# A change to a kernel

A Trainium2 kernel in raw Bass. Each change is traced through the code before it is run; then its result is given, and at the end why.

## The inputs

From the reference program:

~~~python
D_MODEL = 1024
BATCH = 1
SEQ = 512
DEPTH = 1
DEC_BATCH = 8
DEC_SEQ = 1
PAST_LEN = 4096
PAGE_SIZE = 128
HEAD_DIM = 64
NSA_HEADS = 8
NSA_KV_HEADS = 2
NSA_GROUP = NSA_HEADS // NSA_KV_HEADS
NSA_WIDTH = NSA_HEADS * HEAD_DIM
CMP_BLOCK = 32
CMP_STRIDE = 16
CMP_UNITS = CMP_BLOCK // CMP_STRIDE
SEL_BLOCK = 64
N_SELECT = 16
WINDOW = 512
DIFF_HEADS = 8
DIFF_QK_DIM = 32
DIFF_V_DIM = 2 * DIFF_QK_DIM
DIFF_WIDTH = DIFF_HEADS * DIFF_V_DIM
MIX_WIDTH = NSA_WIDTH + DIFF_WIDTH
KV_COLS = 2 * NSA_KV_HEADS * HEAD_DIM
DIFF_QK_COLS = DIFF_HEADS * 2 * DIFF_QK_DIM
PROJ_COLS = NSA_WIDTH + 3 * KV_COLS + 3 * NSA_HEADS + NSA_WIDTH + 2 * DIFF_QK_COLS + 2 * DIFF_WIDTH
ROPE_THETA = 500000.0
ROT_FRACTION = 4
Q_BLOCK = 128
NSA_Q_BLOCK = 64
NORM_EPS = 1e-6
NEG_INF = -1e30
FORCE_SCORE = 1e9
kernel_name = 'hymba_nsa_diffattn_decode_step'
~~~

The reference program's inputs, by name, type and shape:

~~~text
x_prompt: float32 [1, 512, 1024]
x_sample: float32 [8, 1, 1024]
cache_nsa_cmp_kv: float32 [1, 320, 128, 2, 2, 64]
cache_nsa_sel_kv: float32 [1, 320, 128, 2, 2, 64]
cache_diff_k: float32 [1, 320, 128, 8, 2, 32]
cache_diff_v: float32 [1, 320, 128, 8, 64]
state_nsa_win_kv: float32 [1, 8, 512, 2, 2, 64]
page_table: int32 [8, 32]
norm_w: float32 [1, 1024]
w_in: float32 [1, 1024, 3864]
nsa_q_norm: float32 [1, 64]
nsa_kc_norm: float32 [1, 64]
nsa_ks_norm: float32 [1, 64]
nsa_kw_norm: float32 [1, 64]
cmp_pos_k: float32 [1, 32, 64]
cmp_w1_k: float32 [1, 32, 64, 64]
cmp_w2_k: float32 [1, 64, 64]
cmp_pos_v: float32 [1, 32, 64]
cmp_w1_v: float32 [1, 32, 64, 64]
cmp_w2_v: float32 [1, 64, 64]
diff_q_norm: float32 [1, 32]
diff_k_norm: float32 [1, 32]
lambda_q1: float32 [1, 32]
lambda_k1: float32 [1, 32]
lambda_q2: float32 [1, 32]
lambda_k2: float32 [1, 32]
diff_out_norm: float32 [1, 64]
w_out: float32 [1, 1024, 1024]
~~~

## The kernel

This version passes the check below. Parts that the changes do not touch are left out, as marked.

~~~python
import numpy as np
import concourse.bass as bass
from concourse import mybir
from contextlib import ExitStack
F32 = mybir.dt.float32
I32 = mybir.dt.int32
ALU = mybir.AluOpType
ACT = mybir.ActivationFunctionType
AX = mybir.AxisListType
P = 128
D_MODEL, SEQ, DEC = 1024, 512, 8
PAST, PAGE, N_POOL = 4096, 128, 320
PAGES = PAST // PAGE
HD, NH, NKV, GRP = 64, 8, 2, 4
DH, DQ, DV = 8, 32, 64
KC = D_MODEL // P
TILES = SEQ // P
CHUNK, NCHUNK = 512, 8
COLS = CHUNK * NCHUNK
LP = 8
UNITS = PAST // 16
# ... lines 22 to 25 left out
N_TOP = 13
SP_SLOTS = 8
# ... lines 28 to 31 left out
C_QD, C_KD, C_QN = 0, 512, 1024
C_KS, C_KW, C_VS, C_VW = 1536, 1664, 1792, 1920
C_KVC, C_G, C_PAD, C_ZN, C_ZD, C_VD = 2048, 2304, 2328, 2560, 3072, 3584
N_NORM32, N_NORM64 = 32, 12
N_STAT = N_NORM32 + N_NORM64
CONST_COLS = {}
# ... lines 38 to 75 left out
    of, bg = row // 16, row % 16
# ... lines 77 to 79 left out
    add = np.where(cand < N_CAND, 2 * ((cand + 1) % 2) + (bg % 2)[:, None], 0)
# ... lines 81 to 85 left out
    at, cols = 0, []
# ... lines 87 to 91 left out
    return np.ascontiguousarray(np.concatenate(cols, axis=1))
def laid_out(x):
# ... lines 94 to 105 left out
    w_out = x["w_out"][0]
    w_out = np.concatenate([by_rgd(w_out[:512].T).T, w_out[512:]], axis=0)
# ... lines 108 to 119 left out
    pages_bg = np.repeat(np.concatenate([by_block, fixed], axis=2), NKV, axis=1).reshape(P, 11)
    dk = x["cache_diff_k"][0].reshape(n_pool, PAGE, 4, P)
    win = x["state_nsa_win_kv"][0]
# ... lines 123 to 130 stand in the diff
        "x_t": f(xs.T.reshape(KC, P, SEQ + DEC).transpose(1, 0, 2)),
        "w_in": f(w.reshape(KC, P, NCHUNK, CHUNK).transpose(2, 1, 0, 3).reshape(NCHUNK, P, KC * CHUNK)),
        "w_out": f(w_out.reshape(KC, P, D_MODEL).transpose(1, 0, 2)),
# ... lines 134 to 146 left out
def program(nc, src, dst):
    ctx = ExitStack()
    with ctx:
# ... lines 150 to 154 left out
        params = sb("params", [P, 512])
        norm_w = sb("norm_w", [P, KC + 1])
        att = sb("att", [P, 64])
# ... lines 158 to 163 left out
        bias = sb("bias", [P, 2, 2])
# ... lines 165 to 168 left out
        sample = sb("sample", [DEC, COLS])
        o_parts = sb("o_parts", [P, 3, DEC, GRP])
        o_diff = sb("o_diff", [P, 4, DEC])
# ... lines 172 to 176 left out
        proj = sb("proj", [P, TILES, COLS])
        ring = sb("ring", [P, 16384])
        wide = sb("wide", [P, 4104])
# ... lines 180 to 182 left out
        banks = ctx.enter_context(nc.psum_tensor("banks", [P, 8, 512], F32))
        xt_flat = xt[:, :, :].rearrange("p k n -> p (k n)")
        def const(name):
            at, n = CONST_COLS[name]
            return consts[:, at:at + n]
        d_weights, own_rows, own_weights = work[:, 0:64], work[:, 64:72], work[:, 72:80]
        lam_work = work[:, 80:144]
        ident = const("ident")
# ... lines 191 to 218 left out
        own = xn[:, 1024:1088].rearrange("p (j g) -> p j g", g=8)
# ... lines 220 to 240 left out
        c_max, neg_rs, eps_col, out_norm = att[:, 16:48], att[:, 48:52], att[:, 52:53], norm_w[:, KC:KC + 1]
# ... lines 242 to 246 left out
        def p_turned_d(h):
            return xt_flat[:, 1024 * h:1024 * h + 1024].rearrange("p (k n) -> p k n", k=TILES)
        def p_vc_block(r):
# ... lines 250 to 258 stand in the diff
        sel_rows = (work[:, 0:64], picked[:, 0:64])
        w_out = ring[:, 8192:16384].rearrange("p (k n) -> p k n", k=KC)
        x_again = ring[:, 0:4096].rearrange("p (t n) -> p t n", t=TILES)
        x_new_again = ring[0:DEC, 4096:5120]
        new_o_t = xt_flat[:, 0:64].rearrange("p (k n) -> p k n", k=KC)
        S = {}
        def s(name):
            if name not in S:
                S[name] = sem(name)
            return S[name]
# ... lines 269 to 276 left out
            return ap.unsqueeze(at).broadcast_to(list(ap.shape[:at]) + [n] + list(ap.shape[at:]))
        CHUNKS = NCHUNK
        FIRST_BANKS = (3, 4, 6, 7)
# ... lines 280 to 287 stand in the diff
        def turn_number(name):
            return TURNS.index(name)
        def turn_home(name):
# ... lines 291 to 294 left out
            return C_PAD - C_KVC if c == C_KVC // CHUNK else CHUNK
        def w_turn(c):
            return f"w_in{c % 2}", 16 * ((c + 1) // 2)
# ... lines 298 to 306 stand in the diff
            return 2 * (j // 4) + (0, 0, 1, 2)[j % 4]
        STEPS = {"sel_tensor": ("sel_scored", "sel_max_turned", "sel_max_back", "sel_summed", "sel_probs_turned", "sel_valued", "sel_out"),
                 "sel_vector": ("sel_placed", "sel_row_max", "sel_max_paired", "sel_max_neg", "sel_probs", "sel_probs_kept", "sel_values_kept", "sel_out_kept"),
# ... lines 310 to 315 left out
        def sel_step(n, name):
            return n * next(len(at) for at in STEPS.values() if name in at) + step(name)
        def page_dmas(eng, kind, cache, at, to, done):
            _, numbers = nc.values_load_multi_w_load_instructions(
# ... lines 320 to 324 left out
        def load_cmp(eng, kind, b, first=0, last=PAGES // 4):
# ... lines 326 to 331 left out
        def sel_ranked(eng, kind, q, first, last, done="sel_in"):
            _, blocks = nc.values_load_multi_w_load_instructions(
                ids[0:1, bass.ds(N_TOP * q + first - SEL_FIRST, last - first)], engines=[kind], min_val=0, max_val=N_POOL * 4 - 1,
                skip_runtime_bounds_check_because="the DMA checks its own address")
            for n, at in zip(range(first, last), blocks):
                eng.dma_start(sel_kv[64 * (n % 2):64 * (n % 2) + 64, q % 8, n // 2, :],
                              src["sel_cache"][bass.ds(at, 1), :, :].rearrange("o k n -> (o k) n")).then_inc(s(done), 16)
        def sel_fixed(eng, kind, b, done="sel_in"):
            halves = src["sel_cache"][:, :, :].rearrange("(a h g) k n -> a h k g n", h=2, g=2)
            for t in range(2):
                _, (at,) = nc.values_load_multi_w_load_instructions(
                    pages[0:1, bass.ds(b * PAGES + (PAGES - 1) * t, 1)], engines=[kind], min_val=0, max_val=N_POOL - 1,
                    skip_runtime_bounds_check_because="the DMA checks its own address")
# ... lines 345 to 351 stand in the diff
            def load_w(c):
                sp.dma_start(w_ring[:, c % 2, :, 0:width(c)], src["w_in"][c, :, :].rearrange("p (k n) -> p k n", k=KC)[:, :, 0:width(c)]
# ... lines 354 to 364 left out
            sp.dma_start(norm_w[:, :], src["norm_w"][:, :]).then_inc(s("norm_w_in"), 16)
# ... lines 366 to 422 left out
            for v in range(64):
                if v == 4:
                    sp.wait_ge(s("proj_ready"), 28)
                    sp.wait_ge(s("new_proj_ready"), 7)
                    for b in range(2):
                        sel_fixed(sp, mybir.EngineType.SP, b)
                    for q in range(4):
                        sel_load(q)
# ... lines 431 to 450 stand in the diff
            sp.wait_ge(s("p_dv_stored"), 16)
            sp.wait_ge(s("s_stored"), 16 * 7)
            sp.wait_ge(s("stored"), 16 * (1 + TILES + 1))
        @block.tensor
        def _(pe):
            mm, tr = nc.tensor.matmul, nc.tensor.transpose
# ... lines 457 to 524 left out
                    own = bass.AP(tensor=consts, offset=CONST_COLS["ident"][0] + 4 * g,
                                  ap=[[consts.shape[1], P], [40, 4], [1, GRP]])
# ... lines 527 to 741 left out
            def v_step(v):
                b, st = v // 8, v % 8
                pe.wait_ge(s(f"page_in{st % 4}"), 64 * (K_STEPS // 4 + 2 * b + st // 4 + 1))
                if st == 0 and b > 0:
                    pe.wait_ge(s("v_added"), b)
                for i in range(4):
                    last = mm(banks[32 * i:32 * i + 32, 7, :], probs_t[:, 4 * st + i, 32 * (b // 4):32 * (b // 4) + 32],
                              k_ring[:, st % 4, i, :], start=st == 0, stop=st == 7, tile_position=(0, 32 * i))
                last.then_inc(s("v_used"), 1)
# ... lines 751 to 776 left out
            def turn(j):
                r, tp, t, kind, n = duo(j)
# ... lines 779 to 785 left out
                for c in range(2):
                    if kind < 2 and c == 1:
                        break
                    for k in range(t + 1):
# ... lines 790 to 796 stand in the diff
                    pe.wait_ge(s("win_vector"), step("win_read"))
                if m > 0:
                    pe.wait_ge(s("pv_d_kept"), m)
                    pe.wait_ge(s("pv_n_kept"), m)
# ... lines 801 to 814 left out
                for g in range(2):
                    last = mm(banks[64 * g:64 * g + 64, 6, 256:512].rearrange("p (t n) -> p t n", t=2), p_vc_block(r)[:, 64 * g:64 * g + 64],
# ... lines 817 to 831 stand in the diff
                pe.wait_ge(s("pv_n_kept"), SEL_AT[n] // 8)
                for q in (0, 4, 1, 5, 2, 6, 3, 7):
                    last = mm(banks[32 * (q // 4):32 * (q // 4) + 32, 6, :], q_sel[:, 8 * n + q, :], sel_kv[:, q, :, 0:64],
                              start=q % 4 == 0, stop=q % 4 == 3, tile_position=(0, 32 * (q // 4)))
                last.then_inc(s("sel_tensor"), 1)
            def sel_turn_max(n):
                pe.wait_ge(s("sel_vector"), sel_step(n, "sel_row_max"))
                mm(banks[64:65, 6, 0:64], small[0:64, 0:1], ident[0:64, 0:64], start=True, stop=True,
                   tile_position=(0, 64)).then_inc(s("sel_tensor"), 1)
            def sel_turn_back(n):
                pe.wait_ge(s("sel_vector"), sel_step(n, "sel_max_paired"))
                mm(banks[64:128, 6, 64:65], sel_line[0:1, 0:64], ones[0:1, 0:1], start=True, stop=True,
                   tile_position=(0, 64)).then_inc(s("sel_tensor"), 1)
            def sel_sums(n):
                pe.wait_ge(s("sel_exps"), n + 1)
                mm(banks[64:128, 6, 72:73], const("pair")[0:64, 0:64], small[0:64, 2:3], start=True, stop=True,
                   tile_position=(0, 64)).then_inc(s("sel_tensor"), 1)
# ... lines 849 to 852 left out
                last.then_inc(s("sel_tensor"), 1)
            def sel_values(n):
# ... lines 855 to 861 left out
                last.then_inc(s("sel_tensor"), 1)
            def sel_turn_out(n):
                pe.wait_ge(s("sel_vector"), sel_step(n, "sel_values_kept"))
                for qh in range(2):
                    for g in range(2):
                        own = bass.AP(tensor=consts, offset=CONST_COLS["ident"][0] + 36 * g + 16 * qh,
# ... lines 868 to 870 left out
                last.then_inc(s("sel_tensor"), 1)
            for j in range(DUOS + 4):
                for n in range(2):
                    if j == SEL_AT[n] + 5:
# ... lines 875 to 880 stand in the diff
                        last = turn_own(win_rows, banks[:, 6, 256:288], half)
# ... lines 882 to 898 stand in the diff
                    if j == SEL_AT[n] + 1:
                        sel_turn_max(n)
                    if j == SEL_AT[n] + 2:
                        sel_turn_back(n)
                    if j == SEL_AT[n] + 3:
                        sel_sums(n)
                    if j == SEL_AT[n] + 4:
# ... lines 906 to 958 stand in the diff
            A = nc.scalar.activation
            act.wait_ge(s("x_tok_in"), 32)
# ... lines 961 to 963 left out
            A(x_new, x_new, ACT.Square, accum_out=x_rs[0:DEC, TILES:TILES + 1]).then_inc(s("x_squared"), 1)
            act.wait_ge(s("x_means"), 1)
            A(x_rs[:, :], x_rs[:, :], ACT.Sqrt).then_inc(s("x_roots"), 1)
            def keep_tile(n):
# ... lines 968 to 971 left out
                of = banks[:, FIRST_BANKS[t] if c == 0 else 3 + n % 2, 0:width(c)]
# ... lines 973 to 1123 left out
            def exps(j):
                r, tp, t, kind, n = duo(j)
# ... lines 1126 to 1132 left out
            def scale_first(j):
                r, tp, t, kind, n = duo(j)
                act.wait_ge(s("weighed"), nsa_rounds(j))
                e0 = e_slot(j, 0)[:, 0:n]
                A(e0, e0, ACT.Copy, scale=row_sum[:, j % 4, 0:1]).then_inc(s("scaled_first"), 1)
            def keep_b0(j):
                r, tp, t, kind, n = duo(j)
                act.wait_ge(s("turned_p"), j + 1)
                to = p_turned_d(0) if kind == 0 else p_turned_n[:, 2 * (kind - 2), :, :]
                A(to[:, 0:t + 1, P * (t % 2):P * (t % 2) + P], banks[:, 4, 0:n].rearrange("p (k n) -> p k n", n=P),
# ... lines 1143 to 1151 stand in the diff
                if 1 <= j < DUOS + 1 and (j - 1) % 4 >= 2:
                    scale_first(j - 1)
                if 2 <= j < DUOS + 2 and j % 4 != 3:
# ... lines 1155 to 1179 stand in the diff
            chain = Chain(dve, "vector_steps")
            L = chain.link
            def rotate(x, table, half, heads, rows, t1, t2):
# ... lines 1183 to 1189 left out
            HEADS = ((0, 16, DQ, Q_SCALE_D, ((0, 16, 0),)), (16, 16, DQ, None, ((0, 16, 32),)),
                     (32, 8, HD, Q_SCALE_N, ((0, 8, 64),)), (40, 4, HD, None, ((0, 2, 128), (2, 2, 192))))
            def heads_of(of, c):
                at, n, d, _, _ = HEADS[c]
                return of[:, c * CHUNK:c * CHUNK + n * d].rearrange("p (h d) -> p h d", d=d)
            def mean_squares(of, st, c, tmp):
                at, n, d, _, _ = HEADS[c]
# ... lines 1197 to 1270 left out
            V.tensor_reduce(small[:, 56:58], lam_work.rearrange("p (a d) -> p a d", a=2), AX.X, ALU.add).then_inc(s("lam_dots"), 1)
# ... lines 1272 to 1555 left out
            def keep_b1(j):
                r, tp, t, kind, n = duo(j)
                dve.wait_ge(s("turned_p"), j + 1)
                to = p_turned_d(1) if kind == 1 else p_turned_n[:, 2 * (kind - 2) + 1, :, :]
# ... lines 1560 to 1586 stand in the diff
                dve.wait_ge(s("sel_in"), 16 * (SEL_EARLY + SEL_SHARED * n))
                dve.wait_ge(s("sel_pool_in"), 16 * (SEL_DMAS * (n + 1) - SEL_EARLY - SEL_SHARED * n))
                dve.wait_ge(s("sel_cleared"), n + 1)
                for g in range(2):
                    to = sel_kv[64:128, :, SP_SLOTS - 1, 0].rearrange("p (b h) -> p h b", h=2)[:, g, :]
                    last = V.tensor_copy(to, k_new[64 * g:64 * g + 64, 4, 4 * n:4 * n + 4])
                last.then_inc(s("sel_vector"), 1)
            def sel_max(n):
                dve.wait_ge(s("sel_tensor"), sel_step(n, "sel_scored"))
# ... lines 1596 to 1598 left out
            def sel_pair(n):
                dve.wait_ge(s("sel_tensor"), sel_step(n, "sel_max_turned"))
# ... lines 1601 to 1606 left out
                dve.wait_ge(s("sel_tensor"), sel_step(n, "sel_max_back"))
                V.tensor_scalar(small[0:64, 1:2], banks[64:128, 6, 64:65], -1.0, None, ALU.mult).then_inc(s("sel_vector"), 1)
            def sel_scale(n):
                dve.wait_ge(s("sel_tensor"), sel_step(n, "sel_summed"))
                L(V.reciprocal(small[0:64, 3:4], banks[64:128, 6, 72:73]))
                V.tensor_scalar(p_sel, p_sel, small[0:64, 3:4], None, ALU.mult).then_inc(s("sel_vector"), 1)
            def sel_keep_probs(n):
                dve.wait_ge(s("sel_tensor"), sel_step(n, "sel_probs_turned"))
                for par in range(2):
                    of = banks[0:64, 6, :].rearrange("p (m q t r) -> p t m q r", m=SP_SLOTS, t=2, r=GRP)[:, par, :, :, :]
                    last = V.tensor_copy(p_sel_t[64 * par:64 * par + 64, :, :].rearrange("p m (q r) -> p m q r", r=GRP), of)
                last.then_inc(s("sel_vector"), 1)
            def sel_keep_values(n):
                dve.wait_ge(s("sel_tensor"), sel_step(n, "sel_valued"))
                V.tensor_copy(sel_rows[0], banks[:, 6, 128:192])
                V.tensor_copy(sel_rows[1], banks[:, 6, 192:256]).then_inc(s("sel_vector"), 1)
            def sel_keep_out(n):
                dve.wait_ge(s("sel_tensor"), sel_step(n, "sel_out"))
# ... lines 1625 to 1629 left out
            L(V.tensor_reduce(own_b, const("diag").rearrange("p (b h) -> p b h", b=4), AX.X, ALU.max))
            for j in range(DUOS + 4):
# ... lines 1632 to 1652 stand in the diff
                    if j == SEL_AT[n]:
                        sel_max(n)
# ... lines 1655 to 1661 left out
                        sel_keep_probs(n)
                    if j == SEL_AT[n] + 5:
# ... lines 1664 to 1693 stand in the diff
            L(V.tensor_tensor(d_new, d_new, out_stats.unsqueeze(2).broadcast_to([DEC, DH, DV]), ALU.mult))
# ... lines 1695 to 1721 stand in the diff
            pool.dma_start(dst["s_dk"][:, :], sample[:, C_KD:C_KD + 512]).then_inc(s("s_stored"), 16)
            for c, at in ((0, C_KS), (P, C_VS)):
                pool.dma_start(dst["s_sel"][:, c:c + P], sample[:, at:at + P]).then_inc(s("s_stored"), 16)
            for c, at in ((0, C_KW), (P, C_VW)):
                pool.dma_start(dst["s_win"][:, SEQ - 1, c:c + P], sample[:, at:at + P]).then_inc(s("s_stored"), 16)
            pool.wait_ge(s("kc_normed"), 1)
            pool.dma_start(w1_again, src["w1"][:, :, :, :, :].rearrange("p k h l e -> p (k h) (l e)")).then_inc(s("w1_again_in"), 16)
            pool.wait_ge(s("normed"), 4)
            for name, k_cols, v_cols in (("p_sel", C_KS, C_VS), ("p_win", C_KW, C_VW)):
                for c, at in ((0, k_cols), (P, v_cols)):
                    pool.dma_start(dst[name][:, c:c + P].rearrange("(t p) n -> p t n", p=P), proj[:, :, at:at + P]).then_inc(s("p_ks_stored"), 16)
            pool.wait_ge(s("proj_kept"), 20)
            pool.dma_start(dst["p_cmp"][:, :].rearrange("(t p) n -> p t n", p=P), proj[:, :, C_KVC:C_KVC + 256]).then_inc(s("p_cmp_stored"), 16)
            pool.wait_ge(s("new_proj_used"), 5)
            pool.dma_start(dst["s_cmp"][:, :], sample[:, C_KVC:C_KVC + 256]).then_inc(s("s_stored"), 16)
            pool.wait_ge(s("ranked"), 1)
            pool.wait_ge(s("cmp_tensor"), step("cmp_out"))
            pool.dma_start(win_kt, src["win_kt"][:, :, :]).then_inc(s("win_in"), 16)
            pool.wait_ge(s("win_tensor"), step("win_scored"))
            pool.dma_start(win_v, src["win_v"][:, :, :, :]).then_inc(s("win_in"), 16)
            pool.wait_ge(s("win_in"), 32)
            for b in range(DEC):
                pool.dma_start(win_v[0:1, b, 0, :], sample[b:b + 1, C_VW:C_VW + P]).then_inc(s("win_new_in"), 16)
            pool.wait_ge(s("proj_ready"), 32)
            pool.wait_ge(s("proj_kept"), 32)
            pool.dma_start(dst["p_dv"][:, :].rearrange("(t p) n -> p t n", p=P), proj[:, :, C_VD:C_VD + 512]).then_inc(s("p_dv_stored"), 16)
            pool.wait_ge(s("new_proj_used"), 8)
            pool.dma_start(dst["s_dv"][:, :], sample[:, C_VD:C_VD + 512]).then_inc(s("s_stored"), 16)
            pool.wait_ge(s("pages_in"), 16)
            pool.wait_ge(s("index_ready"), 1)
            for n in range(2):
                if n == 1:
# ... lines 1754 to 1761 stand in the diff
                pool.wait_ge(s("sel_cleared"), n + 1)
                for b in range(4):
# ... lines 1764 to 1767 left out
_OUTS = {"y_p": (SEQ, D_MODEL), "y_s": (DEC, D_MODEL), "p_cmp": (SEQ, 256), "p_sel": (SEQ, 256), "p_win": (SEQ, 256),
         "p_dk": (SEQ, 512), "p_dv": (SEQ, 512), "s_cmp": (DEC, 256), "s_sel": (DEC, 256), "s_win": (DEC, SEQ, 256),
         "s_dk": (DEC, 512), "s_dv": (DEC, 512)}
def build(nc, arrays):
    src = {k: nc.dram_tensor(f"in_{k}", a.shape, mybir.dt.from_np(a.dtype), kind="ExternalInput").ap() for k, a in arrays.items()}
    dst = {k: nc.dram_tensor(f"out_{k}", shape, F32, kind="ExternalOutput").ap() for k, shape in _OUTS.items()}
# ... lines 1774 to 1788 left out
~~~

## The check

Each version is built for the chip and then run in the instruction-level simulator with its race detector on. The run must end, and the outputs must be finite and agree with the reference within bounds. A version can fail by a data race, a semaphore race, a deadlock, NaN or inf, wrong values, a read of memory that it has not written, or a refusal by the build. The simulator fills memory that was never written with NaN and refuses most reads of bytes that still belong to an earlier tile. The race detector takes semaphore waits and drains, with what follows from them, as order. Queue order serves between TensorE's matmuls and transposes, except in the row-tile case below; on another engine it does not order a compute instruction's write after an earlier compute instruction's read, whatever the distance. It also counts as data races, when nothing orders them, two engines on one PSUM bank and 32-partition quadrant, reads included; two matmuls from different row tiles of one tiling mode into one bank and quadrant; and two Pool instructions in which different Q7 cores both read or both write the same 16 partitions, the cores being counted from each operand's start partition. A wait on an engine's compute instruction covers its earlier compute instructions. Most reads of SBUF or PSUM bytes last written under another tensor's name are refused, padding included.

## Change 1, to the kernel above

~~~diff
--- before.py
+++ after.py
@@ -123,8 +123,11 @@
     row = [x["diff_q_norm"][0], x["diff_k_norm"][0], x["nsa_q_norm"][0], x["nsa_ks_norm"][0], x["nsa_kw_norm"][0],
            x["nsa_kc_norm"][0], x["diff_out_norm"][0], x["lambda_q1"][0], x["lambda_k1"][0], x["lambda_q2"][0],
            x["lambda_k2"][0]]
+    heads = z((GRP, 32, 2, 64), np.float32)
+    heads[:, 0, 0], heads[:, 16, 1] = 1.0, 1.0
     return {
         "consts": const_table(),
+        "heads": f(heads.reshape(P, P)),
         "params": f(np.concatenate(row)[None, :]),
         "norm_w": f(np.concatenate([x["norm_w"][0].reshape(KC, P).T, np.tile(x["diff_out_norm"][0], 2)[:, None]], axis=1)),
         "x_nat": f(xs),
@@ -250,9 +253,12 @@
             return proj[:, r, C_PAD + 8:C_PAD + 8 + P]
         def z_t(k):
             return proj[:, :, C_ZN + P * k:C_ZN + P * k + P]
-        def root(r):
-            return wide[:, 512 * r:512 * r + 512]
-        v_own, own_b = xt_flat[:, 2048:2560], att[:, 53:57]
+        def squares(r):
+            return xt_flat[:, 3072 + 256 * r:3072 + 256 * r + 256]
+        def v_own(half):
+            return xt_flat[:, 2048 + 512 * half:2048 + 512 * half + 512]
+        own_b, out_scale, head_rows = att[:, 53:57], squares(0), params[:, 384:512]
+        head_cols = const("blk64")[:, 48:80]
         p_sel = q_nsa[0:64, :, :].rearrange("p b n -> p (b n)")
         p_sel_t = spread[:, :].rearrange("p (m n) -> p m n", m=SP_SLOTS)
         sel_line = work[0:1, 80:144]
@@ -280,8 +286,9 @@
         K_STEPS, K_TURN, K_LATE = 64, 6, (3, 2, 2)
         V_EARLY = 4
         DUOS, SETS = 64, 8
-        SEL_AT = (20, 52)
-        PICK_AT = (29, 61)
+        SEL_AT = (12, 36)
+        PICK_AT, NORM_AT, Y_AT = 65, 44, (52, 55, 60, 63)
+        V_NONE, V_MORE = (15, 33, 36, 39, 42, 44, 47, 50), (54, 57, 59, 62)
         TURNS = ["qd0", "qd1", "qd2", "qd3", "kc0", "kc1", "kc2", "kc3", "kd0", "kd1", "kv0", "kv1", "kd2", "kd3",
                  "qn0", "qn1", "qn2", "qn3", "ks", "kw", "z0", "z1", "z2", "z3", "z4", "z5", "z6", "z7"]
         N_TURNS = len(TURNS)
@@ -298,9 +305,20 @@
         def late_k(i):
             before = K_TURN * 6 + sum(K_LATE[n % 3] for n in range(min(i, 12)))
             return range(before, before + (K_LATE[i % 3] if i < 12 else 0))
+        def of_set(m):
+            return m % GRP, 1 - m // GRP
         def duo(j):
-            r, tp, t, kind = j // 16, (j // 8) % 2, 2 * ((j // 8) % 2) + (j % 8) // 4, j % 4
-            return r, tp, t, kind, P * (t + 1)
+            r, tp = of_set(j // 8)
+            t = 2 * tp + (j % 8) // 4
+            return r, tp, t, j % 4, P * (t + 1)
+        def spread_at(half, r):
+            n = r // 2 if half else r % 2
+            return banks[:, 4 + r % 2 if half else 6, 256 * n:256 * n + 256]
+        V_ROUNDS = [j for j in range(DUOS) for _ in range(int(j not in V_NONE) + int(j in V_MORE))]
+        def v_steps(j):
+            return [V_EARLY + n for n, at in enumerate(V_ROUNDS) if at == j]
+        def y_steps(j):
+            return [n for p, at in enumerate(Y_AT) for n in range(KC * p, KC * p + KC) if at + (n % KC) // 3 == j]
         def copies_before(j, b):
             return 3 * (j // 4) + ((0, 1, 1, 2), (0, 0, 1, 2))[b][j % 4]
         def nsa_rounds(j):
@@ -345,7 +363,8 @@
                 eng.dma_start(sel_kv[64 * t:64 * t + 64, 2 * (b % 4):2 * (b % 4) + 2, 0, :],
                               halves[bass.ds(at, 1), t, :, :, :].rearrange("o k g n -> (o k) g n")).then_inc(s(done), 16)
         SEL_FIRST, SEL_LAST = 2, 2 + N_TOP
-        SEL_DMAS, SEL_EARLY, SEL_SHARED = 4 * 2 + 8 * N_TOP, 2 * 2 + 4 * N_TOP, 2 * N_TOP
+        SEL_DMAS, SEL_EARLY, SEL_SHARED = 4 * 2 + 8 * N_TOP, 2 * 2 + 5 * N_TOP, 3 * N_TOP
+        SEL_MORE, W_OUT_AT = 25, V_EARLY + next(v for v in range(64) if v >= V_EARLY and V_ROUNDS[v - V_EARLY] > SEL_AT[1] + 4)
         block = ctx.enter_context(nc.Block())
         @block.sync
         def _(sp):
@@ -431,20 +450,29 @@
                 if v == 8:
                     sp.wait_ge(s("proj_ready"), 32)
                     sp.wait_ge(s("new_proj_ready"), NCHUNK)
+                if v == SEL_MORE:
+                    sp.wait_ge(s("sel_tensor"), sel_step(0, "sel_valued"))
+                if SEL_MORE <= v < SEL_MORE + N_TOP:
+                    n = SEL_FIRST + v - SEL_MORE
+                    sel_ranked(sp, mybir.EngineType.SP, 13, n, n + 1)
+                if v in (W_OUT_AT, W_OUT_AT + 2):
+                    c = (v - W_OUT_AT) // 2
+                    if c == 0:
+                        sp.wait_ge(s("sel_tensor"), sel_step(1, "sel_valued"))
+                    sp.dma_start(w_out[:, :, 512 * c:512 * c + 512], src["w_out"][:, :, 512 * c:512 * c + 512]).then_inc(s(f"w_out_in{c}"), 16)
                 load_v(v)
-            sp.wait_ge(s("sel_tensor"), sel_step(1, "sel_valued"))
-            sp.dma_start(w_out, src["w_out"][:, :, :]).then_inc(s("w_out_in"), 16)
             sp.wait_ge(s("v_used"), 64)
             sp.dma_start(x_again, src["x_nat"][0:SEQ, :].rearrange("(t p) n -> p t n", p=P)).then_inc(s("x_again_in"), 16)
             sp.dma_start(x_new_again, src["x_nat"][SEQ:SEQ + DEC, :]).then_inc(s("x_again_in"), 16)
             sp.dma_start(dst["s_win"][:, 0:SEQ - 1, :].rearrange("b (s k) n -> b s (k n)", s=7),
                          src["win_nat"][:, 1:SEQ, :].rearrange("b (s k) n -> b s (k n)", s=7)).then_inc(s("stored"), 16)
-            for n, t in enumerate((0, 1, 3, 2)):
+            for n, t in enumerate((2, 3, 0, 1)):
                 if n == TILES - 1:
                     sp.wait_ge(s("new_y_ready"), 1)
                     sp.dma_start(dst["y_s"][:, :], sample[:, 1024:2048]).then_inc(s("stored"), 16)
                 sp.wait_ge(s("y_ready"), n + 1)
-                sp.dma_start(dst["y_p"][t * P:(t + 1) * P, :], proj[:, t, 1024:2048]).then_inc(s("stored"), 16)
+                at = 1024 if t < 2 else C_ZN
+                sp.dma_start(dst["y_p"][t * P:(t + 1) * P, :], proj[:, t, at:at + 1024]).then_inc(s("stored"), 16)
             sp.wait_ge(s("p_dk_stored"), 16)
             sp.wait_ge(s("p_ks_stored"), 64)
             sp.wait_ge(s("p_cmp_stored"), 16)
@@ -790,7 +818,7 @@
                         last = tr(banks[:, 4 + (kind if kind < 2 else c), P * k:P * k + P], e_slot(j, c)[:, P * k:P * k + P], ident)
                 last.then_inc(s("turned_p"), 1)
             def values(m):
-                r, tp = m // 2, m % 2
+                r, tp = of_set(m)
                 pe.wait_ge(s("b0_kept"), 6 * m + 6)
                 pe.wait_ge(s("b1_kept"), 6 * m + 6)
                 if m == 0:
@@ -817,15 +845,58 @@
                               proj[:, 2 * tp:2 * tp + 2, C_KVC + P * g:C_KVC + P * g + P], start=False, stop=True,
                               tile_position=(0, 64 * g), skip_group_check=True)
                 last.then_inc(s("pv_n"), 1)
-            def pick(half):
-                pe.wait_ge(s("v_added"), 4 * half + 4)
-                pe.wait_ge(s("pv_d_kept"), 3 + 4 * half)
-                pe.wait_ge(s("pv_n_kept"), 3 + 4 * half)
-                for m in range(4):
-                    own = const("diag").rearrange("p (b m h) -> p m b h", b=4, m=4)[:, m, :, :]
-                    last = mm(banks[:, 6, 8 * m:8 * m + 8].rearrange("p (b h) -> p b h", b=4), v_own[:, P * m:P * m + P], own,
-                              start=True, stop=True)
+            def pick():
+                pe.wait_ge(s("v_added"), DEC)
+                for half in range(2):
+                    for m in range(4):
+                        own = const("diag").rearrange("p (b m h) -> p m b h", b=4, m=4)[:, m, :, :]
+                        at = 32 * half + 8 * m
+                        last = mm(banks[:, 7, at:at + 8].rearrange("p (b h) -> p b h", b=4), v_own(half)[:, P * m:P * m + P], own,
+                                  start=True, stop=True)
                 last.then_inc(s("v_picked"), 1)
+            def out_sums(half):
+                if half == 0:
+                    pe.wait_ge(s("pv_d_kept"), GRP + 1)
+                    pe.wait_ge(s("pv_n_kept"), GRP + 1)
+                pe.wait_ge(s("out_squared"), GRP * (half + 1))
+                for r in range(GRP):
+                    last = mm(banks[32 * r:32 * r + 32, 6 - half, 0:256], head_cols, squares(r), start=True, stop=True,
+                              tile_position=(0, 32 * r))
+                last.then_inc(s("out_summed"), 1)
+            def out_spread(half, pair):
+                pe.wait_ge(s("heads_in"), 16)
+                pe.wait_ge(s("out_inverse"), half + 1)
+                if half == 0 and pair == 1:
+                    pe.wait_ge(s("out_gated"), 2)
+                for r in (2 * pair, 2 * pair + 1):
+                    pe.wait_ge(s("out_spread"), GRP * half + r)
+                    mm(spread_at(half, r), head_rows[32 * r:32 * r + 32, :], out_scale[32 * r:32 * r + 32, :],
+                       start=True, stop=True, tile_position=(32 * r, 0)).then_inc(s("out_spread"), 1)
+            def out_block(t, k):
+                at = C_QN + P * k if k < 4 else C_QD + P * (k - 4)
+                return proj[:, t, at:at + P]
+            def y_step(n):
+                p, k = n // KC, n % KC
+                t, c = 2 + p % 2, p // 2
+                if n == 0:
+                    pe.wait_ge(s("out_gated"), GRP)
+                if k == 0 and p % 2 == 0:
+                    pe.wait_ge(s("pv_d_kept"), Y_AT[p] // 8)
+                    pe.wait_ge(s("pv_n_kept"), Y_AT[p] // 8)
+                    pe.wait_ge(s(f"w_out_in{c}"), 16)
+                if k == 0 and p > 0:
+                    pe.wait_ge(s("y_kept"), p)
+                last = mm(banks[:, 6, :], out_block(t, k), w_out[:, k, 512 * c:512 * c + 512], start=k == 0, stop=k == KC - 1)
+                if k == KC - 1:
+                    last.then_inc(s("y_out"), 1)
+            def turn_new_out():
+                pe.wait_ge(s("o_diff_kept"), 1)
+                for r in range(GRP):
+                    for br in range(4):
+                        of = o_parts[:, br, :, r] if br < 3 else o_diff[:, r, :]
+                        last = mm(banks[32 * br:32 * br + DEC, 7, P * r:P * r + P], of, ident, start=True, stop=True,
+                                  tile_position=(0, 32 * br))
+                last.then_inc(s("new_out_turned"), 1)
             def sel_scores(n):
                 pe.wait_ge(s("sel_vector"), sel_step(n, "sel_placed"))
                 pe.wait_ge(s("pv_d_kept"), SEL_AT[n] // 8)
@@ -875,6 +946,13 @@
                         sel_values(n)
                 if j < DUOS:
                     scores_of(j)
+                if j == NORM_AT:
+                    out_sums(0)
+                if j in (NORM_AT + 2, NORM_AT + 4):
+                    out_spread(0, (j - NORM_AT) // 2 - 1)
+                if j not in Y_AT:
+                    for n in y_steps(j):
+                        y_step(n)
                 if j == 1:
                     pe.wait_ge(s("win_vector"), step("win_rows_kept"))
                     for half in range(2):
@@ -882,17 +960,24 @@
                     last.then_inc(s("win_tensor"), 1)
                 if j >= 10 and j % 8 == 2:
                     m = j // 8 - 1
-                    if m in (3, 7):
-                        pe.wait_ge(s("o_diff_kept"), m // 4 + 1)
+                    if m == 5:
+                        pe.wait_ge(s("out_gated"), GRP)
+                    if m >= 6:
+                        pe.wait_ge(s("y_kept"), 2 * m - 10)
                     if m in (SEL_AT[0] // 8, SEL_AT[1] // 8):
                         pe.wait_ge(s("sel_vector"), sel_step(0 if m == SEL_AT[0] // 8 else 1, "sel_out_kept"))
                     values(m)
                 if 2 <= j < DUOS + 2:
                     turn(j - 2)
-                if j in PICK_AT:
-                    pick(PICK_AT.index(j))
-                if j + V_EARLY < 64:
-                    v_step(j + V_EARLY)
+                if j == PICK_AT:
+                    pick()
+                if j == PICK_AT + 2:
+                    turn_new_out()
+                for v in v_steps(j):
+                    v_step(v)
+                if j in Y_AT:
+                    for n in y_steps(j):
+                        y_step(n)
                 for n in range(2):
                     if j == SEL_AT[n]:
                         sel_scores(n)
@@ -906,53 +991,40 @@
                         sel_turn_probs(n)
                     if j == SEL_AT[n] + 5:
                         sel_turn_out(n)
+            def y_part(t, k):
+                for c in range(2):
+                    last = mm(banks[:, 2 * t + c, :], out_block(t, k), w_out[:, k, 512 * c:512 * c + 512], start=k == 0, stop=k == KC - 1)
+                return last
             pe.wait_ge(s("exps"), DUOS)
-            for br in range(3):
-                for r in range(GRP):
-                    last = tr(banks[0:DEC, br, P * r:P * r + P], o_parts[:, br, :, r], ident)
-            pe.wait_ge(s("o_diff_kept"), 2)
-            for m in range(4):
-                last = tr(banks[0:DEC, 3, P * m:P * m + P], o_diff[:, m, :], ident)
-            last.then_inc(s("new_out_turned"), 1)
+            for k in range(3):
+                y_part(0, k)
+            out_sums(1)
+            for k in range(3):
+                y_part(1, k)
             pe.wait_ge(s("pv_n_kept"), SETS)
-            for r in range(GRP):
-                pe.wait_ge(s("out_squared"), r + 1)
-                mm(banks[:, 4 + r, :], const("blk64"), root(r), start=True, stop=True).then_inc(s("out_summed"), 1)
-            def y_part(t, k, first, last_one):
-                at = C_QN + P * k if k < 4 else C_QD + P * (k - 4)
-                o = proj[:, t, at:at + P]
-                for c in range(2):
-                    last = mm(banks[:, 2 * t + c, :], o, w_out[:, k, 512 * c:512 * c + 512], start=first, stop=last_one)
-                return last
-            pe.wait_ge(s("w_out_in"), 16)
-            pe.wait_ge(s("new_out_read"), 1)
-            for t in range(2):
-                for k in range(4):
-                    y_part(t, k, k == 0, False)
+            y_part(0, 3)
+            out_spread(1, 0)
+            out_spread(1, 1)
+            y_part(1, 3)
             for k in range(4, KC):
-                pe.wait_ge(s("out_gated"), k - 3)
-                for t in range(2):
-                    last = y_part(t, k, False, k == KC - 1)
-                    if k == KC - 1:
-                        last.then_inc(s("y_summed"), 1)
+                pe.wait_ge(s("out_gated"), GRP + k - 3)
+                last = y_part(0, k)
+            last.then_inc(s("y_summed"), 1)
             pe.wait_ge(s("new_gated"), 1)
-            pe.wait_ge(s("out_roots"), GRP)
             for k in range(KC):
-                last = tr(banks[:, 4, DEC * k:DEC * k + DEC], sample[:, P * k:P * k + P], ident[0:DEC, 0:DEC])
+                last = tr(banks[:, 7, DEC * k:DEC * k + DEC], sample[:, P * k:P * k + P], ident[0:DEC, 0:DEC])
             last.then_inc(s("new_o_turned"), 1)
-            for k in range(KC):
-                last = y_part(3, k, k == 0, k == KC - 1)
-            last.then_inc(s("y_summed"), 1)
+            for k in (4, 5):
+                y_part(1, k)
             pe.wait_ge(s("new_o_kept"), 1)
-            pe.wait_ge(s("y_ready"), 1)
             for c in range(2):
                 for m in range(2):
                     for i in range(4):
-                        last = mm(banks[32 * i:32 * i + DEC, c, :], new_o_t[:, i + 4 * m, :], w_out[:, i + 4 * m, 512 * c:512 * c + 512],
+                        last = mm(banks[32 * i:32 * i + DEC, 6 + c, :], new_o_t[:, i + 4 * m, :], w_out[:, i + 4 * m, 512 * c:512 * c + 512],
                                   start=m == 0, stop=m == 1, tile_position=(0, 32 * i))
             last.then_inc(s("new_y_summed"), 1)
-            for k in range(KC):
-                last = y_part(2, k, k == 0, k == KC - 1)
+            for k in (6, 7):
+                last = y_part(1, k)
             last.then_inc(s("y_summed"), 1)
         @block.scalar
         def _(act):
@@ -1143,9 +1215,23 @@
                   ACT.Copy).then_inc(s("b0_kept"), 1)
             def keep_d(m):
                 act.wait_ge(s("pv_n"), m + 1)
-                q = C_QD + P * (m // 2)
-                A(proj[:, 2 * (m % 2):2 * (m % 2) + 2, q:q + P], banks[:, 6, 0:256].rearrange("p (t n) -> p t n", t=2),
+                r, tp = of_set(m)
+                A(proj[:, 2 * tp:2 * tp + 2, C_QD + P * r:C_QD + P * r + P], banks[:, 6, 0:256].rearrange("p (t n) -> p t n", t=2),
                   ACT.Copy).then_inc(s("pv_d_kept"), 1)
+            def square(m):
+                r, tp = of_set(m)
+                act.wait_ge(s("pv_d_kept"), m + 1)
+                if m >= GRP:
+                    act.wait_ge(s("out_spread"), GRP)
+                A(squares(r).rearrange("p (t n) -> p t n", t=2), proj[:, 2 * tp:2 * tp + 2, C_QD + P * r:C_QD + P * r + P],
+                  ACT.Square).then_inc(s("out_squared"), 1)
+            def out_roots(half):
+                act.wait_ge(s("out_summed"), half + 1)
+                A(out_scale, banks[:, 6 - half, 0:256], ACT.Sqrt, bias=eps_col, scale=1.0 / DV).then_inc(s("out_roots"), 1)
+            def keep_y(p):
+                t, c = 2 + p % 2, p // 2
+                act.wait_ge(s("y_out"), p + 1)
+                A(proj[:, t, C_ZN + 512 * c:C_ZN + 512 * c + 512], banks[:, 6, :], ACT.Copy).then_inc(s("y_kept"), 1)
             for j in range(DUOS + 4):
                 if j < DUOS:
                     exps(j)
@@ -1155,25 +1241,29 @@
                     keep_b0(j - 2)
                 if j >= 10 and j % 8 == 2:
                     keep_d(j // 8 - 1)
-                if j == 30:
+                for m in range(SETS):
+                    if j == (8 * m + 11 if m != GRP else 8 * m + 19):
+                        square(m)
+                if j == NORM_AT:
+                    out_roots(0)
+                if j - 2 in Y_AT:
+                    keep_y(Y_AT.index(j - 2))
+                for n in range(2 * j, min(2 * j + 2, N_TOP)):
+                    sel_ranked(act, mybir.EngineType.Activation, 7, SEL_FIRST + n, SEL_FIRST + n + 1)
+                if j == SEL_AT[0] + 6:
                     act.wait_ge(s("sel_tensor"), sel_step(0, "sel_valued"))
-                if 30 <= j < 43:
-                    for n in range(2 * (j - 30), 2 * (j - 29)):
+                if SEL_AT[0] + 6 <= j < SEL_AT[0] + 19:
+                    for n in range(2 * (j - SEL_AT[0] - 6), 2 * (j - SEL_AT[0] - 5)):
                         sel_ranked(act, mybir.EngineType.Activation, 14 + n // N_TOP, SEL_FIRST + n % N_TOP, SEL_FIRST + n % N_TOP + 1)
                 for n in range(2):
                     if j == SEL_AT[n] + 2:
                         act.wait_ge(s("sel_vector"), sel_step(n, "sel_max_neg"))
                         A(p_sel, banks[0:64, 6, :], ACT.Exp, bias=small[0:64, 1:2], accum_out=small[0:64, 2:3]).then_inc(s("sel_exps"), 1)
-            act.wait_ge(s("pv_d_kept"), SETS)
-            for r in range(GRP):
-                A(root(r).rearrange("p (t n) -> p t n", t=TILES), proj[:, :, C_QD + P * r:C_QD + P * r + P], ACT.Square).then_inc(s("out_squared"), 1)
-            for r in range(GRP):
-                act.wait_ge(s("out_summed"), r + 1)
-                A(root(r), banks[:, 4 + r, :], ACT.Sqrt, bias=eps_col, scale=1.0 / DV).then_inc(s("out_roots"), 1)
+            out_roots(1)
             act.wait_ge(s("new_out_means"), 1)
             A(out_stats, out_stats, ACT.Sqrt).then_inc(s("new_out_roots"), 1)
             act.wait_ge(s("new_o_turned"), 1)
-            A(new_o_t, banks[:, 4, 0:DEC * KC].rearrange("p (k n) -> p k n", k=KC), ACT.Copy).then_inc(s("new_o_kept"), 1)
+            A(new_o_t, banks[:, 7, 0:DEC * KC].rearrange("p (k n) -> p k n", k=KC), ACT.Copy).then_inc(s("new_o_kept"), 1)
         @block.vector
         def _(dve):
             V = nc.vector
@@ -1560,27 +1650,36 @@
                 V.tensor_copy(to[:, 0:t + 1, P * (t % 2):P * (t % 2) + P], banks[:, 5, 0:n].rearrange("p (k n) -> p k n", n=P)
                               ).then_inc(s("b1_kept"), 1)
             def keep_n(m):
-                r, tp = m // 2, m % 2
+                r, tp = of_set(m)
                 dve.wait_ge(s("pv_d_kept"), m + 1)
                 V.tensor_tensor(proj[:, 2 * tp:2 * tp + 2, C_QN + P * r:C_QN + P * r + P],
                                 banks[:, 6, 256:512].rearrange("p (t n) -> p t n", t=2), z_t(r)[:, 2 * tp:2 * tp + 2, :],
                                 ALU.mult).then_inc(s("pv_n_kept"), 1)
             def add_v(b):
                 dve.wait_ge(s("v_used"), 8 * b + 8)
-                own = own_b[:, b % 4:b % 4 + 1]
-                if b == 4:
-                    dve.wait_ge(s("v_picked"), 1)
+                own, to = own_b[:, b % 4:b % 4 + 1], v_own(b // 4)
                 if b % 4 == 0:
-                    V.tensor_scalar(v_own, banks[:, 7, :], own, None, ALU.mult).then_inc(s("v_added"), 1)
+                    V.tensor_scalar(to, banks[:, 7, :], own, None, ALU.mult).then_inc(s("v_added"), 1)
                 else:
                     dve.wait_ge(s("v_added"), b)
-                    V.scalar_tensor_tensor(v_own, banks[:, 7, :], own, v_own, ALU.mult, ALU.add).then_inc(s("v_added"), 1)
-            def keep_v(half):
-                dve.wait_ge(s("v_picked"), half + 1)
-                for h in range(2):
-                    last = V.tensor_copy(o_diff[64 * h:64 * h + 64, :, 4 * half:4 * half + 4],
-                                         banks[64 * h:64 * h + 64, 6, 0:32].rearrange("p (m b h) -> p h m b", m=4, b=4)[:, h, :, :])
+                    V.scalar_tensor_tensor(to, banks[:, 7, :], own, to, ALU.mult, ALU.add).then_inc(s("v_added"), 1)
+            def keep_v():
+                dve.wait_ge(s("v_picked"), 1)
+                for half in range(2):
+                    for h in range(2):
+                        of = banks[64 * h:64 * h + 64, 7, 32 * half:32 * half + 32].rearrange("p (m b h) -> p h m b", m=4, b=4)
+                        last = V.tensor_copy(o_diff[64 * h:64 * h + 64, :, 4 * half:4 * half + 4], of[:, h, :, :])
                 last.then_inc(s("o_diff_kept"), 1)
+            def invert_roots(half):
+                dve.wait_ge(s("out_roots"), half + 1)
+                V.reciprocal(out_scale, out_scale).then_inc(s("out_inverse"), 1)
+            def gate(half, r):
+                tp = 1 - half
+                dve.wait_ge(s("out_spread"), GRP * half + r + 1)
+                o = proj[:, 2 * tp:2 * tp + 2, C_QD + P * r:C_QD + P * r + P]
+                of = spread_at(half, r).rearrange("p (t n) -> p t n", t=2)
+                L(V.scalar_tensor_tensor(o, of, out_norm, o, ALU.mult, ALU.mult))
+                V.tensor_tensor(o, o, z_t(4 + r)[:, 2 * tp:2 * tp + 2, :], ALU.mult).then_inc(s("out_gated"), 1)
             def sel_clear():
                 V.memset(sel_kv[64:128, :, SP_SLOTS - 1, :], 0.0).then_inc(s("sel_cleared"), 1)
             def sel_place(n):
@@ -1632,21 +1731,27 @@
                 for n in range(2):
                     if j == SEL_AT[n] + 5:
                         sel_keep_values(n)
-                if j < DUOS and j % 8 == V_EARLY:
-                    add_v(j // 8)
+                for b in range(DEC):
+                    if j == V_ROUNDS[8 * b + 7 - V_EARLY] + 1:
+                        add_v(b)
                 if j < DUOS:
                     mask_max(j)
                 if j == 1:
                     dve.wait_ge(s("win_tensor"), step("win_out"))
                     V.tensor_copy(o_parts[:, 2, :, :], banks[:, 6, 256:288].rearrange("p (b r) -> p b r", r=GRP)).then_inc(s("win_vector"), 1)
-                if j - 1 in PICK_AT:
-                    keep_v(PICK_AT.index(j - 1))
+                if j == PICK_AT + 1:
+                    keep_v()
                 if 1 <= j < DUOS + 1:
                     scale(j - 1)
                 if 2 <= j < DUOS + 2 and j % 4 != 2:
                     keep_b1(j - 2)
                 if j >= 11 and j % 8 == 3:
                     keep_n(j // 8 - 1)
+                if j == NORM_AT + 1:
+                    invert_roots(0)
+                if j in (NORM_AT + 2, NORM_AT + 4):
+                    gate(0, j - NORM_AT - 2)
+                    gate(0, j - NORM_AT - 1)
                 for n in range(2):
                     if j == SEL_AT[n] - 1:
                         sel_place(n)
@@ -1664,30 +1769,32 @@
                         sel_keep_out(n)
                         if n == 0:
                             sel_clear()
+            dve.wait_ge(s("x_again_in"), 32)
+            dve.wait_ge(s("y_kept"), 4)
+            for t in (2, 3):
+                y = proj[:, t, C_ZN:C_ZN + 1024]
+                V.tensor_tensor(y, y, x_again[:, t, :], ALU.add).then_inc(s("y_ready"), 1)
+            invert_roots(1)
             dve.wait_ge(s("new_out_turned"), 1)
             o_new = sample[:, 0:512].rearrange("p (h d) -> p h d", d=HD)
             d_new = sample[:, 512:1024].rearrange("p (h d) -> p h d", d=HD)
-            scratch = xt_flat[0:DEC, 512:1024].rearrange("p (h d) -> p h d", d=HD)
+            scratch = xt_flat[0:DEC, 2048:2560].rearrange("p (h d) -> p h d", d=HD)
             dve.wait_ge(s("s_stored"), 16 * 7)
             for br in range(3):
                 w = new_gates.rearrange("p (b h) -> p b h", b=3)[:, br, :].unsqueeze(2).broadcast_to([DEC, NH, HD])
-                of = banks[0:DEC, br, :].rearrange("p (h d) -> p h d", d=HD)
+                of = banks[32 * br:32 * br + DEC, 7, :].rearrange("p (h d) -> p h d", d=HD)
                 L(V.tensor_tensor(scratch if br else o_new, of, w, ALU.mult))
                 if br:
                     L(V.tensor_tensor(o_new, o_new, scratch, ALU.add))
             L(V.tensor_tensor(scratch, sample[:, C_VD:C_VD + 512].rearrange("p (h d) -> p h d", d=HD),
                               own_a.unsqueeze(2).broadcast_to([DEC, DH, DV]), ALU.mult))
-            V.tensor_tensor(d_new, scratch, banks[0:DEC, 3, :].rearrange("p (h d) -> p h d", d=HD), ALU.add).then_inc(s("new_out_read"), 1)
+            V.tensor_tensor(d_new, scratch, banks[96:96 + DEC, 7, :].rearrange("p (h d) -> p h d", d=HD), ALU.add).then_inc(s("new_out_read"), 1)
             dve.wait_ge(s("new_out_read"), 1)
             L(V.tensor_tensor(scratch, d_new, d_new, ALU.mult))
             L(V.tensor_reduce(out_stats, scratch, AX.X, ALU.add))
             V.tensor_scalar(out_stats, out_stats, 1.0 / DV, EPS, ALU.mult, ALU.add).then_inc(s("new_out_means"), 1)
             for r in range(GRP):
-                o = proj[:, :, C_QD + P * r:C_QD + P * r + P]
-                dve.wait_ge(s("out_roots"), r + 1)
-                L(V.reciprocal(root(r), root(r)))
-                L(V.scalar_tensor_tensor(o, o, out_norm, root(r).rearrange("p (t n) -> p t n", t=TILES), ALU.mult, ALU.mult))
-                V.tensor_tensor(o, o, z_t(4 + r), ALU.mult).then_inc(s("out_gated"), 1)
+                gate(1, r)
             dve.wait_ge(s("new_out_roots"), 1)
             L(V.reciprocal(out_stats, out_stats))
             L(V.tensor_scalar(out_stats, out_stats, 1.0 - LAM_INIT, None, ALU.mult))
@@ -1695,27 +1802,26 @@
             L(V.tensor_tensor(d_new, d_new, bc(params[0:DEC, 320:384], DH, 1), ALU.mult))
             gated = sample[:, 0:1024].rearrange("p (u n) -> p u n", u=2)
             V.tensor_tensor(gated, gated, new_z, ALU.mult).then_inc(s("new_gated"), 1)
-            dve.wait_ge(s("x_again_in"), 32)
             dve.wait_ge(s("new_z_gated"), 1)
             def add_x(t, turn):
                 dve.wait_ge(s("y_summed"), turn)
                 V.tensor_tensor(proj[:, t, 1024:2048].rearrange("p (c n) -> p c n", c=2), banks[:, 2 * t:2 * t + 2, :],
                                 x_again[:, t, :].rearrange("p (c n) -> p c n", c=2), ALU.add).then_inc(s("y_ready"), 1)
             add_x(0, 1)
-            add_x(1, 2)
-            add_x(3, 3)
             dve.wait_ge(s("new_y_summed"), 1)
             y = sample[:, 1024:2048].rearrange("p (c n) -> p c n", c=2)
-            L(V.tensor_tensor(y, banks[0:DEC, 0:2, :], x_new_again.rearrange("p (c n) -> p c n", c=2), ALU.add))
+            L(V.tensor_tensor(y, banks[0:DEC, 6:8, :], x_new_again.rearrange("p (c n) -> p c n", c=2), ALU.add))
             for i in range(1, 4):
-                last = V.tensor_tensor(y, y, banks[32 * i:32 * i + DEC, 0:2, :], ALU.add)
+                last = V.tensor_tensor(y, y, banks[32 * i:32 * i + DEC, 6:8, :], ALU.add)
                 if i < 3:
                     L(last)
             last.then_inc(s("new_y_ready"), 1)
-            add_x(2, 4)
+            add_x(1, 2)
         @block.gpsimd
         def _(pool):
             pool.dma_start(pages_bg[:, :], src["pages_bg"][:, :]).then_inc(s("pages_bg_in"), 16)
+            pool.wait_ge(s("lam_dots"), 1)
+            pool.dma_start(head_rows, src["heads"][:, :]).then_inc(s("heads_in"), 16)
             pool.wait_ge(s("normed"), 2)
             pool.dma_start(dst["p_dk"][:, :].rearrange("(t p) n -> p t n", p=P), proj[:, :, C_KD:C_KD + 512]).then_inc(s("p_dk_stored"), 16)
             pool.wait_ge(s("new_normed"), 2)
@@ -1754,8 +1860,8 @@
                     pool.wait_ge(s("sel_tensor"), sel_step(0, "sel_valued"))
                 for b in range(2 + 2 * n, 4 + 4 * n):
                     sel_fixed(pool, mybir.EngineType.Pool, b, "sel_pool_in")
-                for q in range(4 + 4 * n, 8 + 8 * n):
-                    if q < 14:
+                for q in range(4 + 4 * n, 7 + 8 * n):
+                    if q < 13:
                         sel_ranked(pool, mybir.EngineType.Pool, q, SEL_FIRST, 6, "sel_pool_in")
                         sel_ranked(pool, mybir.EngineType.Pool, q, 6, 10, "sel_pool_in")
                         sel_ranked(pool, mybir.EngineType.Pool, q, 10, SEL_LAST, "sel_pool_in")
~~~

### Trace

1. Hunks in order.
- Host: new input `heads` [128,128].
- `squares(r)` = xt_flat 3072+256r, `v_own(half)` = 2048+512·half, `out_scale` = squares(0), `head_rows` = params[:,384:512], `head_cols` = blk64[:,48:80].
- SEL_AT (12,36), PICK_AT 65, NORM_AT 44, Y_AT, V_NONE, V_MORE.
- `of_set`, `duo`, `spread_at` (bank 6 for half 0, banks 4/5 for half 1), V_ROUNDS, `y_steps`.
- SEL_EARLY, SEL_SHARED, SEL_MORE, W_OUT_AT.
- SP: q=13 loads, w_out in two halves (`w_out_in0/1`), y stores reordered.
- PE: `values` uses `of_set`; new `pick` (bank 7), `out_sums` (banks 6/5), `out_spread`, `y_step` (bank 6), `turn_new_out` (bank 7); new loop slots; new tail.
- ACT: `keep_d`, `square`, `out_roots`, `keep_y`, q=7 loads, new_o_t from bank 7.
- DVE: `keep_n`, `add_v`, `keep_v`, `invert_roots`, `gate`; loop slots; tail on banks 6/7.
- Pool: `heads` DMA; q ranges.

2. V schedule. V_ROUNDS has 64−8+4 = 60 entries, v=4..63. v7→j3, v15→11, v23→20, v31→28, v39→38, v47→51, v55→57, v63→63. `add_v(b)` runs one round later: 4, 12, 21, 29, 39, 52, 58, 64. v8 (j=4) waits `v_added` 1, v40 (j=40) waits 5, v56 (j=58) waits 7; each is produced at or before that round. No cycle in these printed waits.

3. Selection DMA counts. `sel_in` for n=0: SP 4+52, ACT q=7 13, total 69 = SEL_EARLY. For n=1: plus SP q=13 (13) and ACT q=14,15 (26) = 108 = 69+39. `sel_pool_in`: 4+39 = 43 = 112−69; then 8+5·13 = 73, total 116 = 224−108. The second batches on SP and ACT come after `sel_valued`(0), which follows the first waits, so no increments mix. ACT's q=7 loads read `ids` from j=0; the writer of `ids` and the waits in `exps` are left out.

4. W_OUT_AT. The first v with round above 40 is v=41, so loads go out at v=45 and 47, behind `sel_valued`(1) at PE j=41, which needs V pages only up to v40. PE waits `w_out_in0` at j=52 and `w_out_in1` at j=60. `load_v` is left out.

5. Operands and values. The `params` row is 32+32+4·64 = 320, then diff_out_norm at 320:384, the lambdas at 384:512. Pool overwrites 384:512 after `lam_dots`, and PE reads it after `heads_in` 16. xt has 8·520 = 4160 columns and squares end at 4096. Taking `blk64` by its name as block-diagonal (its construction is left out), `head_cols` columns 0..15 sum head 0 and 16..31 head 1; `heads` picks rows 0 and 16 and spreads them to 64 partitions each. `tile_position=(32*r,0)` matches the start partitions of `head_rows` and `out_scale`, as the Trainium skill, "TensorE: Matmul & The Clock Gate", requires. In the DVE tail each instruction has one PSUM input and its SBUF inputs start at partition 0.

6. Bank 6 up to j=45. `values(m)` runs at j=8m+10. `sel_scores(0)` at 12 waits kept counts 1; `values(1)` at 18 waits `sel_out_kept`(0). `sel_scores(1)` at 36 waits 4; `values(4)` at 42 waits `sel_out_kept`(1). `out_sums(0)` at 44 waits both kept counts 5 and `out_squared` 4 (squares at j=11,19,27,35). `out_roots(0)` waits `out_summed` 1, `invert_roots(0)` waits `out_roots` 1, `out_spread` waits `out_inverse` 1. Each handover has its wait.

7. j=46, `out_spread(0,0)`. r=0 waits `out_spread` 0, writes `banks[:,6,0:256]`, increments to 1. r=1 waits `out_spread` 1, writes `banks[:,6,256:512]`, increments to 2. The self-wait orders the two row tiles. `head_rows[32r:32r+32,:]` has 128 columns, so both matmuls write all four quadrants.
On DVE at j=46, `gate(0,0)` has `dve.wait_ge(s("out_spread"), GRP * half + r + 1)` = 1, then `scalar_tensor_tensor` reads `spread_at(0,0)` = bank 6, columns 0:256, all partitions. The value 1 releases both the DVE read and the r=1 matmul into the same bank.

8. Does another DVE wait at j=46 put the read after the r=1 matmul?
- `add_v`: not scheduled at 46.
- `mask_max(46)` and `scale(45)`: bodies left out. Their PE partner `scores_of(46)` stands before `out_spread` in the PE loop, and the ACT work through round 45 waits at most on `turn(43)`, PE round 45.
- `keep_b1(j - 2)` would wait `turned_p` 45, produced by `turn(44)` after `out_spread`, but it is guarded by `j % 4 != 2`, and 46 % 4 = 2 skips it.
- `keep_n`: needs j % 8 == 3.
The r=1 matmul for its part waits on nothing from `gate(0,0)`; `out_gated` 2 is waited only for pair 1. The Trainium skill, "PSUM — Partial Sum Buffer", states that a TensorE write and a VectorE read on one bank and quadrant collide even at disjoint columns, and the check counts that pair as a data race. The two accesses are unordered on every schedule.

9. j=48. Pair 1 waits `out_gated` 2 before rewriting bank 6. DVE runs `keep_b1(46)` (48 % 4 = 0), waiting `turned_p` 47; `turn(46)` is issued after both matmuls of pair 1, so `gate(0,2)` is covered. `values(5)` at 50 waits `out_gated` 4.

10. y steps. p0 occupies j=52..54, p1 55..57, p2 60..62, p3 63..65. p0 waits kept counts 6, p2 waits 7, p>0 waits `y_kept` p. `values(6)` waits `y_kept` 2 and `values(7)` waits 4; `keep_y` runs at 54, 57, 62, 65. `keep_y` overwrites z of tiles 2,3, last read by `keep_n(0..3)` and `gate(0,·)`, both behind the waits at n=0. `square(4)` at 51 rewrites `out_scale` after `out_spread` 4.

11. Tail. Bank 7: `pick` waits `v_added` 8, `turn_new_out` waits `o_diff_kept`, the transposes wait `new_gated`, the new-y matmuls wait `new_o_kept`. `out_sums(1)` on bank 5 follows `out_squared` 8, which follows `values(7)` and its `b1_kept` 48. `spread_at(1,r)`: r=0 bank 4 low, r=1 bank 5 low, r=2 bank 4 high, r=3 bank 5 high. `gate(1,0)` waits `out_spread` 5 and reads bank 4; r=2 writes bank 4 after `out_spread` 6 with no wait on `out_gated`. DVE's earlier waits (`y_kept` 4, `out_roots` 2, `new_out_turned`, `x_again_in`, `s_stored`) all stem from before these matmuls. The same collision recurs here, and on bank 5 for `gate(1,1)` against r=3.

12. Weighing. The counts balance, no cycle appears in the printed waits, and the new operands are legal. The first fault met is the bank 6 pair at j=46: `gate(0,0)` reading against the r=1 `out_spread` matmul, unordered by any printed line. The bank 4/5 pairs of the tail come later. The early ACT read of `ids` is only a possibility resting on omitted lines. The forecast is a data race, as a PSUM bank conflict.

Verdict before the run: it fails with a data race (chance of passing: 7 in 100).

### Result

The version failed with a data race.

~~~text
PsumBankConflict: PSUM bank conflict (core 0): DVE READ(banks) and the earlier PE WRITE(banks) both use PSUM bank 6, partitions 0-31, and nothing orders them: the earlier instruction is PE instruction #2266 and engine DVE is only synchronized with PE instructions through #2265.
Prior Instruction I-8528 :  PE Matmult wait:S[out_spread]>=1 out=[dt.float32@banks_set+3328:[[4096, 128], [1, 256]]] in=[dt.float32@xt_set+136192:[[4160, 32], [1, 256]], dt.float32@params_set+16768:[[512, 32], [1, 128]]] start_tensor_calc=True stop_tensor_calc=True tile_size=(32, 128) tile_position=(32, 0)  update:S[out_spread]++1
Current Instruction I-12087 : DVE TensorScalarPtr wait:S[out_spread]>=1 out=[dt.float32@proj_set+8192:[[16384, 128], [4096, 2], [1, 128]]] in=[dt.float32@banks_set+3072:[[4096, 128], [1, 256]], dt.float32@norm_w_set+8:[[9, 128], [1, 1]], dt.float32@proj_set+8192:[[16384, 128], [4096, 2], [1, 128]]] op0=AluOpType.mult reverse0=False op1=AluOpType.mult reverse1=False apply_transpose=False is_tensor_scalar_addr=False is_scalar_tensor_tensor=True is_tensor_tensor_scan=False negate_second_output=False  update:S[vector_steps]++1
~~~

## Trying a fix

Steps 7 and 8 found this: #2266 is the r=1 `out_spread` write at bank 6, columns 256:512; DVE's `out_spread`>=1 covers only #2265. Step 11's tail pairs share it. `gate` must await the bank's last matmul; waiting in PE instead would serialize spreads behind gates.

~~~diff
--- before.py
+++ after.py
@@ -1676,5 +1676,5 @@
             def gate(half, r):
                 tp = 1 - half
-                dve.wait_ge(s("out_spread"), GRP * half + r + 1)
+                dve.wait_ge(s("out_spread"), 2 * GRP if half else 2 * (r // 2) + 2)
                 o = proj[:, 2 * tp:2 * tp + 2, C_QD + P * r:C_QD + P * r + P]
                 of = spread_at(half, r).rearrange("p (t n) -> p t n", t=2)
~~~

Half 0 now waits 2, 2, 4, 4 and half 1 waits 8, so every matmul into a gated bank precedes its read. Pair 1 still waits `out_gated` 2, which needs only pair 0; the tail spreads wait on no gate of half 1. No cycle results. The remaining risk is a later fault, in the y steps, the tail or left-out lines, which this stop hid; the printed waits there appear sufficient. Chance of passing: 82 in 100.

The patched version passed the check.

The pass confirms the cause and the patch cures it. The forecast's "must await the bank's last matmul" and "every matmul into a gated bank precedes its read" are false for half 0: r=2 and r=3 write bank 6 after the first two gates, held back by `out_gated` 2. Bank 4's gates needed 7, so waiting for 8 also puts them after r=3's matmul, which writes only bank 5. The tail's waits were not tested alone, and the patched version was not run on a chip.

## Why change 1 failed

The deciding rule is in the Trainium skill, "PSUM — Partial Sum Buffer": two engines on one bank and quadrant collide even at disjoint columns. Before the change each `out_summed` matmul filled its own bank, `banks[:, 4 + r, :]`, so a per-matmul count was enough for its reader. A chip would be harmed where the two overlap (not run): that page reports error status 1004 and mostly wrong data for colliding readers.

The trace in hindsight. Steps 7 and 8 decided it and hold. Step 5's "one PSUM input" should read at most one, since tail instructions such as `V.reciprocal(out_stats, out_stats)` have none.

Step 8 rested on the left-out bodies of `mask_max`, `scale` and `exps`; the message settles it, DVE being synchronized with PE only through #2265. Step 5 guessed `blk64` from its name, step 3 left the writer of `ids` open, and step 4 lacked `load_v`; the patched version keeps those lines, so the check does not object to them. Step 11's tail collisions were not run on their own; the repaired wait of 8 orders them.

To carry over. When several matmuls fill different columns of one PSUM bank and a reader on another engine waits on a per-matmul count, check that each matmul that can write that bank and quadrant is either ordered before the read, by that count or by another wait, or held back until the read is done, not only the one that wrote the columns being read.
